# A change to a kernel

A Trainium2 kernel in raw Bass. Each change is traced through the code before it is run; then its result is given, and at the end why.

## The inputs

From the reference program:

~~~python
D_MODEL = 1024
BATCH = 1
SEQ = 256
DEPTH = 1
CHUNK = 64
LEFT_CHUNKS = 8
BAND = (LEFT_CHUNKS + 1) * CHUNK
N_HEADS = 8
HEAD_DIM = 64
ATTN_W = N_HEADS * HEAD_DIM
CONV_W = D_MODEL // 2
CONV_K = 3
MAX_REL_PAST = 256
NUM_REL = (CHUNK - 1) + MAX_REL_PAST + 1
PLE_DIM = 256
N_GROUPS = 4
EXPERTS_PER_GROUP = 8
N_EXPERTS = N_GROUPS * EXPERTS_PER_GROUP
TOP_K = 2
D_EXPERT = 512
BLK = 128
EPS = 1e-6
IN_WIDTHS = [ATTN_W, ATTN_W, ATTN_W, CONV_W, CONV_W, CONV_W, D_MODEL, D_MODEL]
IN_TOTAL = sum(IN_WIDTHS)
SPLITS = [int(v) for v in np.cumsum(IN_WIDTHS)[:-1]]
MEM_LEN = 256
NEG_INF = -1e30
BIG = 1e30
GLA_HEADS = 4
GLA_DK = 64
GLA_DV = 128
GLA_RANK = 16
GLA_TAU = 16.0
GLA_CHUNK = 64
NSA_HEADS = 8
NSA_KV_GROUPS = 2
NSA_HPG = NSA_HEADS // NSA_KV_GROUPS
NSA_DH = 64
CMP_BLOCK = 32
CMP_STRIDE = 16
CMP_HIDDEN = 128
SLC_BLOCK = 64
SLC_TOPK = 16
WINDOW = 512
Q_BLOCK = 128
REL_BUCKETS = 32
REL_MAX_DIST = 2048
XA_HEADS = 4
XA_DH = D_MODEL // XA_HEADS
PEER_HEADS = 8
def setup_inputs(seed=0):
    out = dict(first_inputs(seed))
    for name, value in second_inputs(seed + 1).items():
        if name != "x":
            out[name + "_2"] = value
    return out
def setup_inputs(seed=0):
    import zlib
    import numpy as np
    out = dict(_drawn_inputs(seed))
    spreads = {}
    factors = {'g_q': 4.453,
     'g_k': 8.0,
     'b_group': 4.688,
     'b_router': 6.493,
     'g_ple': 6.606,
     'b_ple_gate': 5.897,
     'norm_mix_2': 2.733,
     'gla_gate_b_2': 2.753,
     'gla_out_norm_2': 4.922,
     'cmp_pos_k_2': 8.0,
     'norm_xattn_2': 8.0,
     'norm_mem_2': 8.0,
     'norm_ffn_2': 23.2,
     'norm_final_2': 7.609,
     'cmp_pos_v_2': 2.942}
    for name, (base, spread) in spreads.items():
        noise = np.random.default_rng([zlib.crc32(name.encode()), seed]).standard_normal(out[name].shape)
        drawn = base * np.exp(spread * noise) if base else spread * noise
        out[name] = jnp.asarray(drawn.astype(out[name].dtype))
    for name, factor in factors.items():
        out[name] = (out[name] * factor).astype(out[name].dtype)
    return out
~~~

## The kernel

This version passes the check below. Parts that the changes do not touch are left out, as marked.

~~~python
from contextlib import ExitStack
import numpy as np
import concourse.bass as bass
from concourse import mybir
F32 = mybir.dt.float32
F32R = mybir.dt.float32r
U32 = mybir.dt.uint32
ALU = mybir.AluOpType
ACT = mybir.ActivationFunctionType
X = mybir.AxisListType.X
P = 128
T = 256
TT = T // P
D = 1024
KT = D // P
NEG = -1e30
EPS = 1e-6
HEADS = 8
DH = 64
# ... lines 20 to 27 left out
BATCHES = EXPERTS // BATCH
BUCKETS = 32
TAB = 512
N_CMP = 15
# ... lines 32 to 38 stand in the diff
DEPTH = 3
GROUPS = 8
TOPK = 16
NKEYS = 128
# ... lines 43 to 55 left out
def distance_buckets():
    n = np.arange(T)
    far = 16 + np.floor(np.log(np.maximum(n, 1) / 16.0) / np.log(128.0) * 16).astype(np.int64)
    bucket = np.where(n < 16, n, np.minimum(far, BUCKETS - 1))
# ... lines 60 to 62 left out
class Chain:
    def __init__(self, eng, sem):
        self.eng, self.sem, self.n = eng, sem, 0
    def __call__(self, ins):
        ins.then_inc(self.sem, 1)
# ... lines 68 to 86 left out
def lay_out(inputs):
# ... lines 88 to 91 left out
    for kind, slots in zip(("first", "later"), weight_slots()):
        packed = np.zeros((len(slots), P, SLOT), np.float32)
        for n, pieces in enumerate(slots):
            at = 0
# ... lines 96 to 105 left out
def build(nc, w, buckets, out):
    with ExitStack() as ctx:
        def sb(name, shape, dt=F32):
            return ctx.enter_context(nc.sbuf_tensor(name, shape, dt))
        sems = {}
        def S(name):
            if name not in sems:
                sems[name] = ctx.enter_context(nc.semaphore(name))
            return sems[name]
        bank = [ctx.enter_context(nc.psum_tensor(f"bank{i}", [P, 512], F32)) for i in range(8)]
        table_dram = nc.dram_tensor("distance_table", [HEADS, TAB], F32, kind="Internal")
        ident = sb("ident", [P, P])
        mirror = sb("mirror", [P, P])
        ones = sb("ones", [P, P])
        iota = sb("iota", [P, P])
        vecs = sb("vecs", [P, P])
        eps = sb("eps", [P, 1])
# ... lines 123 to 136 left out
        idx8 = sb("idx8", [P, TT, 16], U32)
        idx8f = sb("idx8f", [P, TT, 16])
        earlier = sb("earlier", [P, P])
        fullest = sb("fullest", [P, 1])
# ... lines 141 to 149 stand in the diff
        cmp_w2 = sb("cmp_w2", [P, 2, DH])
        pos_rows = sb("pos_rows", [SUB, 2, P])
        posT = sb("posT", [P, 2, SUB])
        cmp_h = sb("cmp_h", [P, 2, 2 * N_CMP])
        k_cmpT = sb("k_cmpT", [P, 2 * N_CMP])
        v_cmp = sb("v_cmp", [N_CMP, 2, DH])
        nsa_gate = sb("nsa_gate", [P, TT, 3 * HEADS])
        gla_stat = sb("gla_stat", [P, 3, TT * GLA_HEADS])
# ... lines 158 to 163 left out
        def piece(at, *shape):
            n = int(np.prod(shape))
            assert at + n <= ARENA, (at, shape)
            v = arena[:, at:at + n]
# ... lines 168 to 174 left out
        def scratch(at, *shape):
            return piece(SCR + at, *shape)
# ... lines 177 to 180 left out
        B0 = 3072
# ... lines 182 to 194 left out
        def part(name, at, *shape):
# ... lines 196 to 248 left out
        gqkT = scratch(B0, 4, T)
        gv = scratch(B0 + 1024, TT, 512)
        gr = scratch(B0 + 2048, TT, 512)
        loga = scratch(B0 + 3072, 2, T)
        bcum = scratch(B0 + 3584, 2, T)
        nqT = scratch(B0 + 4096, 4, T)
        kvT = scratch(B0 + 5120, 4, T)
# ... lines 256 to 266 stand in the diff
        bias_c = scratch(B0 + 12288, HEADS, T)
        dist_oh = scratch(B0 + 9728, T)
        dist_row = scratch(B0 + 10240, TAB)
        mem_tok = scratch(B0, TT, D)
# ... lines 271 to 279 left out
        tab_lo = [part(f"tab_lo_{r}", arena_at + 4 * (TABLE + D * r), D) for r in range(PR)]
        DT = TABLE + PR * D
        tab_hi = [part(f"tab_hi_{r}", arena_at + 4 * (DT + D * r), D) for r in range(HI)]
        x_hi = part("x_hi", arena_at + 4 * (DT + HI * D), KT, T)
# ... lines 284 to 288 left out
        e_hi = part("e_hi", arena_at + 4 * HOT, 2, T)
        e_lo = part("e_lo", arena_at + 4 * (HOT + 512), 2, T)
# ... lines 291 to 336 left out
        def phase_end(eng, key):
            phases[key] = phases.get(key, 0) + 1
            eng.drain().then_inc(S("phase"), 1)
            eng.wait_ge(S("phase"), 3 * phases[key])
        def units_block1():
            for qt in range(TT):
                for head in range(HEADS):
                    r, nb = DH * (head % 2), qt + 1
                    q0 = P * qt
                    yield dict(
                        q=[qT[r:r + DH, head // 2, q0:q0 + P]], k=[kT[r:r + DH, head // 2, 0:P * nb]], n=P * nb,
                        bias=[bias1[:, head, q0 - P * b:q0 - P * b + P] for b in range(nb)],
# ... lines 349 to 351 left out
        def units_nsa():
            for qt in range(TT):
                q0 = P * qt
                for head in range(HEADS):
                    r, g, nb = DH * (head % 2), head // 4, qt + 1
                    q = [nqT[r:r + DH, head // 2, q0:q0 + P]]
                    yield dict(
                        q=q, k=[k_cmpT[r:r + DH, N_CMP * g:N_CMP * g + N_CMP]], n=N_CMP,
                        bias=[bias_c[0:N_CMP, head, q0:q0 + P]], v=[[v_cmp[:, g, :]]],
                        gate=nsa_gate[:, qt, 3 * head:3 * head + 1], base=r, start=True, last=False, dest=None)
                    for b3 in range(2):
                        yield dict(
                            q=q, k=[dupT[r:r + DH, 2 * b3 + g, 0:P * nb]], n=P * nb,
                            bias=[bias_sw[:, head, q0 - P * b:q0 - P * b + P] for b in range(nb)],
# ... lines 366 to 434 left out
        def attention_dve(dve, at, units):
# ... lines 436 to 443 left out
            def norm(u):
# ... lines 445 to 450 left out
                if a["gate"] is None:
                    ins = nc.vector.tensor_scalar(probs(u)[:, 0:n], probs(u)[:, 0:n],
                                                  unit[:, 2, u % DEPTH:u % DEPTH + 1], None, ALU.mult)
                else:
                    ins = nc.vector.tensor_scalar(probs(u)[:, 0:n], probs(u)[:, 0:n],
# ... lines 456 to 474 left out
            def copy(u):
                nb, n = (units[u]["n"] + P - 1) // P, min(P, units[u]["n"])
                act.wait_ge(S("att_turns"), u0 + u + 1)
                if u >= 2:
                    act.wait_ge(S("att_values"), u0 + u - 1)
                nc.scalar.copy(att_pt[0:n, u % 2, 0:nb, :].rearrange("p b q -> p (b q)"),
                               bank[2 + u % 2][0:n, 0:P * nb]).then_inc(S("att_turned"), 1)
# ... lines 482 to 541 left out
        def project_tok(pe, tag, wv, kt, c0, cols, t, src, bias=None):
# ... lines 543 to 555 left out
        SPLIT = {"mix": range(0, 10), "mix2": range(LATE_AT + 5, LATE_AT + 9),
                 "mem": range(LATE_AT + 11, LATE_AT + 15),
                 "xa": range(LATE_AT + 15, LATE_AT + 17), "peer": range(LATE_AT + 19, LATE_AT + 21)}
        LAYERS = list(SPLIT)
# ... lines 560 to 577 left out
        def layer_act(act, tag, read, before=None):
# ... lines 579 to 635 left out
        def layer_tok(pe, tag, name, ports, s, bias=None):
# ... lines 637 to 667 left out
        def spread(ap, n):
            return ap.unsqueeze(len(ap.shape)).to_broadcast(list(ap.shape) + [n])
# ... lines 670 to 673 left out
        def _(pe):
# ... lines 675 to 904 left out
            for s in range(2):
                mm = nc.tensor.transpose(bank[6][:, SUB * s:SUB * s + SUB], pos_rows[:, s, :], ident[0:SUB, 0:SUB])
            mm.then_inc(S("pos_turned"), 1)
            pe.wait_ge(S("cmp_in_ready"), 2)
            for s in range(2):
                for i in range(SUB):
                    mm = nc.tensor.matmul(bank[2][:, 32 * s:32 * s + 2 * N_CMP], lhsT=cmp_w1[:, s, i, :],
                                          rhs=cmp_in[:, s, i, :, :].rearrange("p g n -> p (g n)"),
                                          start=i == 0, stop=i == SUB - 1)
            mm.then_inc(S("cmp_hidden"), 1)
            pe.wait_ge(S("cmp_gelu"), 1)
            for half in range(2):
                nc.tensor.matmul(bank[3][DH * half:DH * half + DH, 0:2 * N_CMP], lhsT=cmp_w2[:, 0, :],
                                 rhs=cmp_h[:, 0, :], start=True, stop=True)
            for g in range(2):
                mm = nc.tensor.matmul(bank[7][0:N_CMP, DH * g:DH * g + DH],
                                      lhsT=cmp_h[:, 1, N_CMP * g:N_CMP * g + N_CMP], rhs=cmp_w2[:, 1, :],
# ... lines 922 to 962 stand in the diff
            phase_end(pe, "pe")
            residual_pe(pe, "wout", LATE_AT + 9, catT)
            phase_end(pe, "pe")
# ... lines 966 to 984 left out
            for hh in range(PH):
                wait_nT(pe, "peer", 4)
                mm = nc.tensor.transpose(bank[hh // 4][:, P * (hh % 4):P * (hh % 4) + P],
                                         sk_rows[:, 2 * hh:2 * hh + 2, :].rearrange("p a d -> p (a d)"), ident[:, :])
# ... lines 989 to 993 left out
            for t in range(TT):
                for q in range(4):
                    for x in range(4):
                        hp = 2 * (4 * (q % 2) + x) + q // 2
                        rows = slice(DH * (hp % 2), DH * (hp % 2) + DH)
# ... lines 999 to 1030 left out
            def expert_out(u):
# ... lines 1032 to 1036 left out
                for x, (a, b) in enumerate(((e_hi, tab_hi[n % HI]), (e_lo, tab_hi[n % HI]), (e_hi, tab_lo[n % PR]))):
# ... lines 1038 to 1041 left out
                    for c in range(4):
                        mm = nc.tensor.matmul(bank[c][:, :], lhsT=a[:, u % 2, P * (c // 2):P * (c // 2) + P],
                                              rhs=b[:, 512 * (c % 2):512 * (c % 2) + 512],
                                              start=u == 0 and x == 0, stop=u == NKEYS - 1 and x == 2,
                                              skip_group_check=True)
# ... lines 1047 to 1057 left out
        def _(act):
# ... lines 1059 to 1084 left out
            def read_in1(q):
# ... lines 1086 to 1090 left out
                for m in (2 * q - 12, 2 * q - 11):
                    b = tile_in(act, ("in1", m))
                    dst = convT[:, m, :] if m < 12 else sigT[:, m - 12, :]
                    nc.scalar.activation(dst, b[:, 0:T], ACT.Identity if m < 12 else ACT.Sigmoid,
                                         bias=col("b_in", 12 + m)).then_inc(S("tile_read"), 1)
# ... lines 1096 to 1098 left out
            nc.scalar.activation(qk_stat[:, 1, :], qk_stat[:, 0, :], ACT.Sqrt, bias=eps[:, 0:1],
                                 scale=1.0 / DH).then_inc(S("qk_rms"), 1)
# ... lines 1101 to 1117 left out
            for t in range(TT):
                nc.scalar.activation(route[:, t, 12:16], route[:, t, 12:16], ACT.Exp,
                                     accum_out=route[:, t, 16:17]).then_inc(S("group_exp"), 1)
# ... lines 1121 to 1138 left out
            def rows_hi(e, half):
# ... lines 1140 to 1143 left out
                nc.scalar.activation(out_hi[:, 512 * half:512 * half + 512], bank[2 + half][:, :], ACT.Copy,
                                     scale=row_w[:, 0:1]).then_inc(S("out_hi"), 1)
# ... lines 1146 to 1211 left out
            nc.scalar.copy(pT[:, :, :].rearrange("p k t -> p (k t)"), bank[0][:, :]).then_inc(S("pT_ready"), 1)
# ... lines 1213 to 1218 left out
            act.sem_inc(S("gate_ready"), 1)
# ... lines 1220 to 1231 left out
            def read_front():
                for m in range(4):
                    b = tile_in(act, ("kv", m))
                    nc.scalar.copy(kvT[:, m, :], b[:, 0:T]).then_inc(S("tile_read"), 1)
                for s in range(2):
                    for t in range(TT):
                        b = tile_in(act, ("vsw", s, t))
                        nc.scalar.copy(v_sw[:, s, t, :], b[:, 0:P]).then_inc(S("tile_read"), 1)
# ... lines 1240 to 1243 left out
                nc.scalar.copy(glrT[:, :], b[0:16, 0:T]).then_inc(S("tile_read"), 1)
                act.wait_ge(S("tile_read"), tile_no[("glr", 0)] + 1)
                act.sem_inc(S("glr_ready"), 1)
            def read_in2(q):
                if q < 2:
                    for m in (2 * q, 2 * q + 1):
                        b = tile_in(act, ("gqk", m))
                        nc.scalar.activation(gqkT[:, m, :], b[:, 0:T], ACT.Copy, scale=0.125 if m < 2 else 1.0).then_inc(
                            S("tile_read"), 1)
                if q == 1:
                    for c in range(2):
                        b = tile_in(act, ("loga", c))
                        nc.scalar.activation(loga[:, c, :], b[:, 0:T], ACT.Identity,
                                             bias=col("gla_gate_b_2", c)).then_inc(S("tile_read"), 1)
                if q in (3, 5):
                    s = q // 2 - 1
                    for t in range(TT):
                        b = tile_in(act, ("gvr", s, t))
                        nc.scalar.activation((gv, gr)[s][:, t, :], b[:, :], (ACT.Copy, ACT.Silu)[s]).then_inc(
                            S("tile_read"), 1)
                if q >= 6:
                    for m in (2 * q - 12, 2 * q - 11):
                        b = tile_in(act, ("nq", m))
                        nc.scalar.activation(nqT[:, m, :], b[:, 0:T], ACT.Copy, scale=0.125).then_inc(S("tile_read"), 1)
            layer_act(act, "mix2", read_in2, read_front)
            act.wait_ge(S("tile_read"), tile_no[("loga", 1)] + 1)
            tmp = log_tmp
            chain(nc.scalar.activation(tmp, loga[:, :, :], ACT.Abs))
            chain(nc.scalar.activation(tmp, tmp, ACT.Exp, scale=-1.0))
# ... lines 1273 to 1283 stand in the diff
            act.wait_ge(S("cmp_out"), 1)
# ... lines 1285 to 1308 stand in the diff
                table_dram, T - (CMP_BLOCK - 1) - CMP_STRIDE * (N_CMP - 1), CMP_STRIDE, N_CMP, HEADS, TAB, T)).then_inc(S("bias2_in"), 16)
            attention_act(act, NSA, units_nsa())
            phase_end(act, "act")
            act.dma_start(mem_tok[:, :, :], w["mem_2"][0].rearrange("(t p) d -> p t d", p=P)).then_inc(S("mem_in"), 16)
# ... lines 1313 to 1315 left out
            def read_mem(q):
                if q < 4:
                    for m in (2 * q, 2 * q + 1):
                        b = tile_in(act, ("xk", m))
                        nc.scalar.copy(xkT[:, m, :], b[:, 0:T]).then_inc(S("tile_read"), 1)
                    return
                j = (q - 4) // 2
                for t in range(TT if q % 2 else 0):
                    b = tile_in(act, ("xv", j, t))
                    nc.scalar.copy(xv[:, t, 512 * j:512 * j + 512], b[:, :]).then_inc(S("tile_read"), 1)
# ... lines 1326 to 1328 left out
            def read_xq(q):
                for m in (2 * q, 2 * q + 1):
                    b = tile_in(act, ("xq", m))
                    nc.scalar.activation(xqT[:, m, :], b[:, 0:T], ACT.Copy, scale=1.0 / 16).then_inc(S("tile_read"), 1)
# ... lines 1333 to 1343 left out
            def read_pq(q):
                for m in (2 * q, 2 * q + 1):
                    b = tile_in(act, ("pq", m))
                    nc.scalar.copy(pqT[:, m, :], b[:, 0:T]).then_inc(S("tile_read"), 1)
# ... lines 1348 to 1355 left out
            def table_hi(n):
# ... lines 1357 to 1359 left out
                nc.scalar.copy(tab_hi[n % HI][:, :], tab[n % PR]).then_inc(S("table_hi"), 1)
            def gelu(t):
# ... lines 1362 to 1364 left out
                if done < T:
                    ins = nc.scalar.activation(gtab[:, t, done:T], src[:, done:T], ACT.Gelu_apprx_tanh)
                if done:
                    if times_gated[t] > 2:
                        act.wait_ge(S("tile_gated"), times_gated[t] - 2)
                    ins = nc.scalar.activation(fresh[:, t % 2, 0:done], src[:, 0:done], ACT.Gelu_apprx_tanh)
                ins.then_inc(S("expert_gelu"), 1)
            def scale_hot(g):
                act.wait_ge(S("hot_made"), g + 1)
                for tok in range(4):
                    v = hot[:, g % HOTS, 1, tok, :]
                    ins = nc.scalar.activation(v, v, ACT.Copy, scale=idxT[:, 2, 4 * g + tok:4 * g + tok + 1])
                ins.then_inc(S("hot_ready"), 1)
            def gate_ahead(g):
                act.wait_ge(S("gate_scores"), g + 1)
                t = tile_of[g] + 1
                if t < NKEYS:
                    nc.scalar.copy(gtab[:, t:NKEYS, 4 * g:4 * g + 4], gate_bank(g)[:, t:NKEYS, :]).then_inc(
# ... lines 1383 to 1425 left out
        def _(dve):
# ... lines 1427 to 1525 left out
            def one_hots(g):
                for x in range(2):
                    ins = nc.vector.tensor_tensor(
# ... lines 1529 to 1548 left out
            def rows_lo(e, half):
                dve.wait_ge(S("out_hi"), 2 * e + half + 1)
                cols = slice(512 * half, 512 * half + 512)
                nc.vector.scalar_tensor_tensor(out=out_lo[:, cols], in0=bank[2 + half][:, :], scalar=row_w[:, 0:1],
                                               in1=out_hi[:, cols].bitcast(F32), op0=ALU.mult,
                                               op1=ALU.subtract).then_inc(S("out_lo"), 1)
# ... lines 1555 to 1557 left out
            def hid_lo(e):
                dve.wait_ge(S("hid_hi"), e + 1)
                nc.vector.tensor_tensor(hidP[:, :, 1, :], hid.rearrange("p (f s) -> p f s", f=FT),
                                        hidP[:, :, 0, :].bitcast(F32), ALU.subtract).then_inc(S("hid_lo"), 1)
# ... lines 1562 to 1590 left out
            with dve.Else():
                with dve.Fori(0, EXPERTS // 2) as i:
                    for j in range(2):
# ... lines 1594 to 1598 left out
                        for c in range(4):
# ... lines 1600 to 1602 left out
                            nc.vector.scalar_tensor_tensor(out=hs, in0=bank[4 + c][:, :],
                                                           scalar=gatew[:, t, bass.ds(i * 2 + j, 1)], in1=hs,
                                                           op0=ALU.mult, op1=ALU.add).then_inc(S("moe_added"), 1)
# ... lines 1606 to 1608 left out
            for j in range(2):
                for t in range(TT):
# ... lines 1611 to 1615 left out
                    nc.vector.tensor_tensor(hs, hs, g, ALU.add)
# ... lines 1617 to 1621 left out
            chain(nc.vector.tensor_tensor(loga[:, :, :], loga[:, :, :], log_tmp, ALU.subtract))
            chain(nc.vector.tensor_scalar(loga[:, :, :], loga[:, :, :], 0.5 / 16.0, None, ALU.mult))
            for c in range(2):
                nc.vector.tensor_tensor_scan(bcum[:, c, :], loga[:, c, :], loga[:, c, :], 0.0, ALU.add, ALU.add)
# ... lines 1626 to 1631 stand in the diff
                for g in range(2):
                    for half in range(2):
                        rows = slice(DH * half, DH * half + DH)
                        kv = bank[s][rows, T * g:T * g + T].rearrange("p (n a) -> p a n", a=CMP_STRIDE)
                        for far in range(2):
                            ins = nc.vector.tensor_tensor(
# ... lines 1638 to 1721 stand in the diff
            phase_end(dve, "dve")
            residual_dve(dve, "wout")
            phase_end(dve, "dve")
            dve.wait_ge(S("mem_in"), 16)
# ... lines 1726 to 1750 left out
            def best_sums(n):
                t, hh = n // PH, n % PH
# ... lines 1753 to 1758 left out
            def key_indices(n):
# ... lines 1760 to 1769 left out
                for x in range(2):
                    hh = 2 * g + x
# ... lines 1772 to 1778 left out
            def table_lo(n):
                dve.wait_ge(S("table_hi"), n + 1)
                nc.vector.tensor_tensor(tab_lo[n % PR][:, :], tab[n % PR], tab_hi[n % HI][:, :].bitcast(F32),
                                        ALU.subtract).then_inc(S("table_lo"), 1)
            cvf = cv[:, :, :, :].rearrange("p t a k -> p (t a) k")
            def shift_gates():
                chain(nc.vector.tensor_copy(psum16[:, 1, :], cv[:, :, :, 0].rearrange("p t a -> p (t a)")))
                nc.vector.tensor_tensor(cvf, cvf, spread(psum16[:, 1, :], TOPK), ALU.subtract).then_inc(
                    S("gate_shifted"), 1)
            def norm_gates():
# ... lines 1789 to 1791 left out
                nc.vector.tensor_tensor(fin3[:, 2, :, :].rearrange("p t (a k) -> p (t a) k", k=TOPK), cvf,
                                        spread(psum16[:, 1, :], TOPK), ALU.mult).then_inc(S("peer_top"), 1)
            def make_hot(g):
# ... lines 1795 to 1798 left out
                nc.vector.tensor_tensor(hot[:, g % HOTS, :, :, :],
                                        iota[:, :].unsqueeze(1).unsqueeze(1).to_broadcast([P, 2, 4, P]),
                                        spread(idxT[:, 0:2, 4 * g:4 * g + 4], P), ALU.is_equal).then_inc(S("hot_made"), 1)
# ... lines 1802 to 1814 left out
            def expert_lo(u):
                dve.wait_ge(S("expert_hi"), u + 1)
                nc.vector.tensor_tensor(e_lo[:, u % 2, :], gtab[:, u, :], e_hi[:, u % 2, :].bitcast(F32),
                                        ALU.subtract).then_inc(S("expert_lo"), 1)
# ... lines 1819 to 1848 left out
            for c in range(4):
                hs = h[:, c // 2, 512 * (c % 2):512 * (c % 2) + 512]
                nc.vector.tensor_tensor(hs, hs, bank[c][:, :], ALU.add).then_inc(S("h_final"), 1)
# ... lines 1852 to 1854 left out
            chain(nc.vector.reciprocal(stat[:, 2, :], stat[:, 1, :]))
# ... lines 1856 to 1859 left out
        def _(pool):
            chain = Chain(pool, S("pool_chain"))
            nc.gpsimd.memset(eps[:, :], EPS)
            nc.gpsimd.memset(sel_dup[:, :, :], 0.0)
            nc.gpsimd.memset(modmask[:, :], 0.0)
            nc.gpsimd.memset(ident[:, :], 0.0)
            nc.gpsimd.memset(mirror[:, :], 0.0)
            chain(nc.gpsimd.memset(ones[:, :], 1.0))
            nc.gpsimd.iota(iota[:, :], pattern=[[1, P]], base=0, channel_multiplier=0,
                           allow_small_or_imprecise_dtypes=True)
            nc.gpsimd.affine_select(out=ident[:, :], in_=ident[:, :], compare_op=ALU.not_equal, fill=1.0, base=0,
# ... lines 1871 to 1892 stand in the diff
            def load(n, src):
                if n >= RING:
                    m = n - RING
# ... lines 1896 to 1943 left out
~~~

## The check

Each version is built for the chip and then run in the instruction-level simulator with its race detector on. The run must end, and the outputs must be finite and agree with the reference within bounds. A version can fail by a data race, a semaphore race, a deadlock, NaN or inf, wrong values, a read of memory that it has not written, or a refusal by the build. The simulator fills memory that was never written with NaN and refuses most reads of bytes that still belong to an earlier tile.

## Change 1, to the kernel above

~~~diff
--- before.py
+++ after.py
@@ -32,7 +32,8 @@
 CMP_STRIDE = 16
 CMP_BLOCK = 32
 SUB = 16
-NSUB = T // SUB
+FINE = 4
+LEVELS = (64, 16, 4)
 GLA_HEADS = 4
 XHEADS = 4
 PH = 8
@@ -141,9 +142,10 @@
         overfull = sb("overfull", [P, 1], mybir.dt.int32)
         gatew = sb("gatew", [P, TT, EXPERTS])
         sel_dup = sb("sel_dup", [P, 2, P])
-        modmask = sb("modmask", [P, P + SUB])
-        mask_prev = sb("mask_prev", [P, P])
-        mask_same = sb("mask_same", [P, P])
+        modmask = sb("modmask", [P, P + FINE])
+        mask_mid = sb("mask_mid", [P, P])
+        mask_fine = sb("mask_fine", [P, P])
+        mask_near = sb("mask_near", [P, P])
         w_glr = sb("w_glr", [P, KT, 16])
         glrT = sb("glrT", [16, T])
         gate_w2 = sb("gate_w2", [16, 256])
@@ -256,11 +258,24 @@
         v_sw = scratch(B0 + 6144, 2, TT, P)
         dupT = scratch(B0 + 6656, 4, T)
         catT = scratch(B0 + 7680, KT, T)
-        q_dec = scratch(B0 + 9728, 2, T)
-        gla_a = scratch(B0 + 10240, GLA_HEADS, 2, T)
-        diag = scratch(B0 + 12288, NSUB, SUB, SUB)
-        k_dec = scratch(0, 2, 2, T)
-        o_gla = scratch(1024, TT, 512)
+        q_dec = [scratch(B0 + 9728, 2, T), scratch(18368, 2, T), scratch(18880, 2, T)]
+        k_dec = scratch(0, 2, 3, 2 * T)
+        diag = scratch(B0 + 7680, 2 * T // FINE, FINE, FINE)
+        gla_a = scratch(B0 + 10240, 2, 4, P)
+        gla_far_a = scratch(B0 + 11264, 2, 2, P)
+        gla_tmp = scratch(B0 + 13824, 512)
+        gla_sq = scratch(0, 2, 4, P)
+        o_gla = scratch(B0 + 5120, TT, 512)
+        def decayed_q(v, level):
+            n = LEVELS[level]
+            return v[:, :, n:T].rearrange("p c (u i) -> p c u i", i=n)
+        def decayed_k(v, level, w):
+            n = LEVELS[level]
+            return v.rearrange("p c (a i) -> p c a i", i=4 * n)[:, :, :, 0:w * n]
+        def k_of(level, w):
+            return k_dec[:, level % 2, w - 1, :].rearrange("p (c t) -> p c t", c=2)
+        def band(v, delta):
+            return v.rearrange("p v t j -> p v (t j)")[:, :, FINE * delta:FINE * delta + 5 * (3 - delta) + 1:5]
         cmp_w1 = scratch(B0 + 10240, 2, SUB, P)
         cmp_in = scratch(B0 + 14336, 2, SUB, 2, N_CMP)
         bias_sw = scratch(B0 + 10240, HEADS, T)
@@ -922,41 +937,66 @@
                                       start=True, stop=True)
             mm.then_inc(S("cmp_out"), 1)
             phase_end(pe, "pe")
-            pe.wait_ge(S("q_dec_ready"), 2)
-            for u in range(NSUB):
+            def halves():
                 for c in range(2):
-                    pe.wait_ge(S("k_dec_ready"), 2 * u + c + 1)
                     for r in range(2):
-                        rows = slice(DH * r, DH * r + DH)
-                        for st in range(1 if u < NSUB // 2 else 2):
-                            mm = nc.tensor.matmul(bank[2 * c + r][:, T * st + SUB * u:T * st + SUB * u + SUB],
-                                                  lhsT=k_dec[rows, u % 2, c, P * st:P * st + P],
-                                                  rhs=q_dec[rows, c, SUB * u:SUB * u + SUB], start=True, stop=True)
-                    mm.then_inc(S("k_dec_used"), 1)
-            for n in range(4):
-                c, part = n // 2, n % 2
-                pe.wait_ge(S("diag_ready"), n + 1)
-                for r in range(2):
-                    rows = slice(DH * r, DH * r + DH)
-                    dv = diag[rows, 8 * part:8 * part + 8, :, :].rearrange("p u t j -> p (u t) j")
-                    for j in range(SUB):
-                        mm = nc.tensor.matmul(bank[4 + 2 * c + r][:, P * part:P * part + P], lhsT=modmask[rows, SUB - 1 - j:SUB - 1 - j + P],
-                                              rhs=dv[:, :, j], start=j == 0, stop=j == SUB - 1)
-                mm.then_inc(S("diag_used"), 1)
-            pe.wait_ge(S("gla_a_ready"), 1)
-            for t in range(TT):
-                for hh in range(GLA_HEADS):
-                    for st in range(t + 1):
-                        mm = nc.tensor.matmul(bank[t][:, P * hh:P * hh + P], lhsT=gla_a[:, hh, st, P * t:P * t + P],
-                                              rhs=gv[:, st, P * hh:P * hh + P], start=st == 0, stop=st == t)
-            mm.then_inc(S("gla_out"), 1)
-            pe.wait_ge(S("gla_normed"), 1)
-            for hh in range(GLA_HEADS):
-                for t in range(TT):
-                    at = T * (hh % 2) + P * t
-                    mm = nc.tensor.transpose(bank[2 + hh // 2][:, at:at + P], o_gla[:, t, P * hh:P * hh + P],
-                                             ident[:, :])
-            mm.then_inc(S("gla_turned"), 1)
+                        yield c, r, slice(DH * r, DH * r + DH)
+            def gla_far():
+                pe.wait_ge(S("q_dec_ready"), 1)
+                pe.wait_ge(S("k_dec_ready"), 3)
+                for at, w, st in ((0, 1, 0), (64, 3, 1), (128, 2, 0), (192, 3, 0)):
+                    for c, r, rows in halves():
+                        mm = nc.tensor.matmul(bank[r][:, T * c + at:T * c + at + 64],
+                                              lhsT=k_of(0, w)[rows, c, P * st:P * st + P],
+                                              rhs=q_dec[0][rows, c, 64 * w:64 * w + 64], start=True, stop=True)
+                mm.then_inc(S("gla_level"), 1)
+            def gla_near():
+                pe.wait_ge(S("diag_ready"), 1)
+                for j in range(FINE):
+                    for c, r, rows in halves():
+                        dv = diag[rows, 64 * c:64 * c + 64, :, :].rearrange("p v t j -> p (v t) j")
+                        mm = nc.tensor.matmul(bank[6 + r][:, T * c:T * c + T],
+                                              lhsT=modmask[rows, FINE - 1 - j:FINE - 1 - j + P],
+                                              rhs=dv[:, :, j], start=j == 0, stop=j == FINE - 1, skip_group_check=True)
+                mm.then_inc(S("gla_level"), 1)
+            def gla_blocks(level):
+                n = LEVELS[level]
+                pe.wait_ge(S("q_dec_ready"), level + 1)
+                pe.wait_ge(S("k_dec_ready"), 3 * level + 3)
+                def part_w(v, w):
+                    return v.rearrange("p (x w i) -> p x w i", w=4, i=n)[:, :, w, :]
+                for w in range(1, 4):
+                    for t in range(TT):
+                        for c, r, rows in halves():
+                            at = T * c + P * t
+                            mm = nc.tensor.matmul(part_w(bank[2 * level + r][:, at:at + P], w),
+                                                  lhsT=k_of(level, w)[rows, c, P * t:P * t + P],
+                                                  rhs=part_w(q_dec[level][rows, c, P * t:P * t + P], w), start=True,
+                                                  stop=True)
+                mm.then_inc(S("gla_level"), 1)
+            gla_far()
+            gla_near()
+            gla_blocks(1)
+            gla_blocks(2)
+            pe.wait_ge(S("gla_far_copied"), 2)
+            for r in range(2):
+                pe.wait_ge(S("gla_a_ready"), r + 1)
+                for c in range(2):
+                    dv = slice(P * (2 * c + r), P * (2 * c + r) + P)
+                    nc.tensor.matmul(bank[6 + r][:, P * c:P * c + P], lhsT=gla_a[:, r, 2 * c, :],
+                                     rhs=gv[:, 0, dv], start=True, stop=True)
+                    nc.tensor.matmul(bank[6 + r][:, T + P * c:T + P * c + P], lhsT=gla_far_a[:, r, c, :],
+                                     rhs=gv[:, 0, dv], start=True, stop=False)
+                    mm = nc.tensor.matmul(bank[6 + r][:, T + P * c:T + P * c + P], lhsT=gla_a[:, r, 2 * c + 1, :],
+                                          rhs=gv[:, 1, dv], start=False, stop=True)
+                mm.then_inc(S("gla_out"), 1)
+            for r in range(2):
+                pe.wait_ge(S("gla_normed"), r + 1)
+                for c in range(2):
+                    for t in range(TT):
+                        mm = nc.tensor.transpose(bank[2 + r][:, T * c + P * t:T * c + P * t + P],
+                                                 o_gla[:, t, P * (2 * c + r):P * (2 * c + r) + P], ident[:, :])
+                mm.then_inc(S("gla_turned"), 1)
             phase_end(pe, "pe")
             pe.wait_ge(S("bias2_in"), 32)
             attention_pe(pe, NSA, units_nsa())
@@ -1273,11 +1313,27 @@
             nc.scalar.activation(tmp, tmp, ACT.Ln, bias=1.0).then_inc(S("log_part"), 1)
             act.wait_ge(S("cmp_w1_in"), 32)
             phase_end(act, "act")
+            def q_exp(level):
+                act.wait_ge(S("q_diff"), level + 1)
+                v = q_dec[level][:, :, LEVELS[level]:T]
+                nc.scalar.activation(v, v, ACT.Exp).then_inc(S("q_exp"), 1)
+            def k_exp(level):
+                for w in range(1, 4):
+                    act.wait_ge(S("k_diff"), 3 * level + w)
+                    v = decayed_k(k_of(level, w), level, w)
+                    nc.scalar.activation(v, v, ACT.Exp).then_inc(S("k_exp"), 1)
+            q_exp(0)
             act.wait_ge(S("pos_turned"), 1)
             nc.scalar.copy(posT[:, :, :].rearrange("p s i -> p (s i)"), bank[6][:, 0:2 * SUB]).then_inc(S("pos_ready"), 1)
+            k_exp(0)
             act.wait_ge(S("dup_done"), 4)
             for s in range(2):
                 nc.scalar.copy(dupT[:, 2 * s:2 * s + 2, :].rearrange("p g t -> p (g t)"), bank[4 + s][:, :])
+            act.wait_ge(S("diag_diff"), 1)
+            nc.scalar.activation(diag[:, :, :, :], diag[:, :, :, :], ACT.Exp).then_inc(S("diag_exp"), 1)
+            q_exp(1)
+            k_exp(1)
+            q_exp(2)
             act.wait_ge(S("cmp_hidden"), 1)
             nc.scalar.activation(cmp_h[:, :, :], bank[2][:, 0:64].rearrange("p (s n) -> p s n", s=2)[:, :, 0:2 * N_CMP],
                                  ACT.Gelu_apprx_tanh).then_inc(S("cmp_gelu"), 1)
@@ -1285,24 +1341,19 @@
             nc.scalar.copy(k_cmpT[:, :], bank[3][:, 0:2 * N_CMP])
             nc.scalar.copy(v_cmp[:, :, :].rearrange("n g d -> n (g d)"), bank[7][0:N_CMP, 0:P])
             phase_end(act, "act")
-            for c in range(2):
-                act.wait_ge(S("q_diff"), c + 1)
-                nc.scalar.activation(q_dec[:, c, :], q_dec[:, c, :], ACT.Exp).then_inc(S("q_exp"), 1)
-            for u in range(NSUB):
-                for c in range(2):
-                    act.wait_ge(S("k_diff"), 2 * u + c + 1)
-                    nc.scalar.activation(k_dec[:, u % 2, c, :], k_dec[:, u % 2, c, :], ACT.Exp, scale=-1.0).then_inc(
-                        S("k_exp"), 1)
-            for n in range(4):
-                act.wait_ge(S("diag_diff"), n + 1)
-                d = diag[:, 8 * (n % 2):8 * (n % 2) + 8, :, :]
-                nc.scalar.activation(d, d, ACT.Exp).then_inc(S("diag_exp"), 1)
-            act.wait_ge(S("gla_out"), 1)
-            for t in range(TT):
-                nc.scalar.copy(o_gla[:, t, :], bank[t][:, :]).then_inc(S("o_gla_ready"), 1)
-            act.wait_ge(S("gla_squares"), 1)
-            nc.scalar.activation(gla_stat[:, 1, :], gla_stat[:, 0, :], ACT.Sqrt, bias=eps[:, 0:1],
-                                 scale=1.0 / P).then_inc(S("gla_rms"), 1)
+            k_exp(2)
+            act.wait_ge(S("gla_level"), 1)
+            for r in range(2):
+                nc.scalar.copy(gla_far_a[:, r, :, :], bank[r][:, :].rearrange("p (c t) -> p c t", c=2)[:, :, P:T]).then_inc(
+                    S("gla_far_copied"), 1)
+            for r in range(2):
+                act.wait_ge(S("gla_out"), r + 1)
+                for x in range(4):
+                    ins = nc.scalar.activation(gla_sq[:, r, x, :], bank[6 + r][:, P * x:P * x + P], ACT.Square,
+                                               accum_out=gla_stat[:, 0, 4 * r + x:4 * r + x + 1])
+                chain(ins)
+                nc.scalar.activation(gla_stat[:, 1, 4 * r:4 * r + 4], gla_stat[:, 0, 4 * r:4 * r + 4], ACT.Sqrt,
+                                     bias=eps[:, 0:1], scale=1.0 / P).then_inc(S("gla_rms"), 1)
             phase_end(act, "act")
             act.dma_start(bias_sw[:, :, :], toeplitz(table_dram, T - P + 1, 1, P, HEADS, TAB, T)).then_inc(S("bias2_in"), 16)
             act.dma_start(bias_c[0:N_CMP, :, :], toeplitz(
@@ -1626,6 +1677,46 @@
             cg = nsa_gate[:, 0, :].rearrange("p (a b) -> p a b", b=3)[:, :, 0]
             nc.vector.tensor_scalar(cg, cg, late_row[:, 0:1], None, ALU.mult)
             phase_end(dve, "dve")
+            def q_diff(level):
+                n = LEVELS[level]
+                nc.vector.tensor_tensor(decayed_q(q_dec[level], level), decayed_q(bcum, level),
+                                        spread(bcum[:, :, n - 1:T - n:n], n), ALU.subtract).then_inc(S("q_diff"), 1)
+            def k_diff(level):
+                n = LEVELS[level]
+                for w in range(1, 4):
+                    nc.vector.tensor_tensor(decayed_k(k_of(level, w), level, w),
+                                            spread(bcum[:, :, w * n - 1:T:4 * n], w * n),
+                                            decayed_k(bcum, level, w), ALU.subtract).then_inc(S("k_diff"), 1)
+            def q_product(level):
+                dve.wait_ge(S("q_exp"), level + 1)
+                v = q_dec[level][:, :, LEVELS[level]:T]
+                nc.vector.tensor_tensor(v, v, gqkT[:, 0:2, LEVELS[level]:T], ALU.mult).then_inc(S("q_dec_ready"), 1)
+            def k_product(level):
+                for w in range(1, 4):
+                    dve.wait_ge(S("k_exp"), 3 * level + w)
+                    v = decayed_k(k_of(level, w), level, w)
+                    nc.vector.tensor_tensor(v, v, decayed_k(gqkT[:, 2:4, :], level, w),
+                                            ALU.mult).then_inc(S("k_dec_ready"), 1)
+            def diag_diff():
+                b = bcum.rearrange("p c (v t) -> p (c v) t", t=FINE)
+                for delta in range(1, FINE):
+                    ins = nc.vector.tensor_tensor(band(diag, delta), b[:, :, delta:FINE], b[:, :, 0:FINE - delta],
+                                                  ALU.subtract)
+                ins.then_inc(S("diag_diff"), 1)
+            def diag_products():
+                dve.wait_ge(S("diag_exp"), 1)
+                kv = gqkT[:, 2:4, :].rearrange("p c (v j) -> p (c v) j", j=FINE)
+                qv = gqkT[:, 0:2, :].rearrange("p c t -> p (c t)")
+                chain(nc.vector.tensor_tensor(diag, diag, kv.unsqueeze(2).to_broadcast([P, 2 * T // FINE, FINE, FINE]),
+                                              ALU.mult))
+                flat = diag.rearrange("p v t j -> p (v t) j")
+                nc.vector.tensor_tensor(flat, flat, spread(qv, FINE), ALU.mult).then_inc(S("diag_ready"), 1)
+            chain(nc.vector.memset(k_dec[:, :, :, :], 0.0))
+            q_diff(0)
+            k_diff(0)
+            chain(nc.vector.memset(diag[:, :, :, :], NEG))
+            nc.vector.memset(band(diag, 0), 0.0)
+            diag_diff()
             dve.wait_ge(S("dup_done"), 2)
             dve.wait_ge(S("pos_ready"), 1)
             for s in range(2):
@@ -1638,84 +1729,56 @@
                                 cmp_in[rows, s, 8 * far:8 * far + 8, g, :], kv[:, half::2, far:far + N_CMP],
                                 spread(posT[rows, s, 8 * far:8 * far + 8], N_CMP), ALU.add)
                 ins.then_inc(S("cmp_in_ready"), 1)
+            q_diff(1)
+            k_diff(1)
+            q_diff(2)
+            q_product(0)
+            k_product(0)
+            diag_products()
+            q_product(1)
+            k_product(1)
+            q_product(2)
             phase_end(dve, "dve")
-            for c in range(2):
-                chain(nc.vector.tensor_copy(q_dec[:, c, 0:SUB], bcum[:, c, 0:SUB]))
-                nc.vector.tensor_tensor(q_dec[:, c, SUB:T].rearrange("p (u t) -> p u t", t=SUB),
-                                        bcum[:, c, SUB:T].rearrange("p (u t) -> p u t", t=SUB),
-                                        spread(bcum[:, c, SUB - 1:T - SUB:SUB], SUB), ALU.subtract).then_inc(
-                    S("q_diff"), 1)
-            for c in range(2):
-                dve.wait_ge(S("q_exp"), c + 1)
-                nc.vector.tensor_tensor(q_dec[:, c, :], q_dec[:, c, :], gqkT[:, c, :], ALU.mult).then_inc(
-                    S("q_dec_ready"), 1)
-            def k_diff(u):
-                for c in range(2):
-                    if u >= 2:
-                        dve.wait_ge(S("k_dec_used"), 2 * (u - 2) + c + 1)
-                    before = bcum[:, c, SUB * u - 1:SUB * u] if u else 0.0
-                    nc.vector.tensor_scalar(k_dec[:, u % 2, c, :], bcum[:, c, :], before, 0.0, ALU.subtract,
-                                            ALU.max).then_inc(S("k_diff"), 1)
-            k_diff(0)
-            for u in range(NSUB):
-                if u + 1 < NSUB:
-                    k_diff(u + 1)
-                for c in range(2):
-                    dve.wait_ge(S("k_exp"), 2 * u + c + 1)
-                    nc.vector.tensor_tensor(k_dec[:, u % 2, c, :], k_dec[:, u % 2, c, :], gqkT[:, 2 + c, :],
-                                            ALU.mult).then_inc(S("k_dec_ready"), 1)
-            def diag_views(n):
-                c, part = n // 2, n % 2
-                d = diag[:, 8 * part:8 * part + 8, :, :]
-                def by_key(v):
-                    return v[:, P * part:P * part + P].rearrange("p (u t) -> p u t", t=SUB).unsqueeze(2).to_broadcast(
-                        [P, NSUB // 2, SUB, SUB])
-                def by_query(v):
-                    return spread(v[:, P * part:P * part + P], SUB)
-                return c, d, d.rearrange("p u t j -> p (u t) j"), by_key, by_query
-            def diag_diff(n):
-                c, d, flat, by_key, by_query = diag_views(n)
-                if n >= 2:
-                    dve.wait_ge(S("diag_used"), n - 1)
-                chain(nc.vector.tensor_copy(d, by_key(bcum[:, c, :])))
-                chain(nc.vector.tensor_tensor(flat, by_query(bcum[:, c, :]), flat, ALU.subtract))
-                nc.vector.tensor_scalar(flat, flat, 0.0, None, ALU.min).then_inc(S("diag_diff"), 1)
-            def diag_products(n):
-                c, d, flat, by_key, by_query = diag_views(n)
-                dve.wait_ge(S("diag_exp"), n + 1)
-                chain(nc.vector.tensor_tensor(flat, flat, by_query(gqkT[:, c, :]), ALU.mult))
-                nc.vector.tensor_tensor(d, d, by_key(gqkT[:, 2 + c, :]), ALU.mult).then_inc(S("diag_ready"), 1)
-            diag_diff(0)
-            diag_diff(1)
-            diag_products(0)
-            diag_products(1)
-            for n in (2, 3):
-                diag_diff(n)
-                diag_products(n)
-            dve.wait_ge(S("diag_used"), 4)
-            dve.wait_ge(S("k_dec_used"), 2 * NSUB)
-            for hh in range(GLA_HEADS):
-                far, near = bank[hh], bank[4 + hh]
-                tmp = k_dec[:, 0, 0, 0:P]
-                nc.vector.tensor_copy(gla_a[:, hh, 0, P:T], far[:, P:T])
-                for t in range(TT):
-                    a = gla_a[:, hh, t, P * t:P * t + P]
-                    chain(nc.vector.tensor_tensor(a, far[:, T * t + P * t:T * t + P * t + P], mask_prev[:, :], ALU.mult))
-                    chain(nc.vector.tensor_tensor(tmp, near[:, P * t:P * t + P], mask_same[:, :], ALU.mult))
-                    chain(nc.vector.tensor_tensor(a, a, tmp, ALU.add))
-            dve.sem_inc(S("gla_a_ready"), 1)
-            dve.wait_ge(S("o_gla_ready"), TT)
-            og = o_gla[:, :, :].rearrange("p t (a d) -> p (t a) d", d=P)
-            sq = scratch(0, TT * GLA_HEADS, P)
-            chain(nc.vector.tensor_tensor(sq, og, og, ALU.mult))
-            nc.vector.tensor_reduce(gla_stat[:, 0, :], sq, X, ALU.add).then_inc(S("gla_squares"), 1)
-            dve.wait_ge(S("gla_rms"), 1)
-            chain(nc.vector.reciprocal(gla_stat[:, 2, :], gla_stat[:, 1, :]))
-            chain(nc.vector.tensor_tensor(og, og, spread(gla_stat[:, 2, :], P), ALU.mult))
-            nc.vector.tensor_tensor(o_gla[:, :, :], o_gla[:, :, :], gr[:, :, :], ALU.mult).then_inc(S("gla_normed"), 1)
-            dve.wait_ge(S("gla_turned"), 1)
-            for hh in range(GLA_HEADS):
-                nc.vector.tensor_scalar(catT[:, hh, :], bank[2 + hh // 2][:, T * (hh % 2):T * (hh % 2) + T],
+            dve.wait_ge(S("gla_level"), 1)
+            k_diff(2)
+            k_product(2)
+            def masked(level, r, mask):
+                n = LEVELS[level]
+                x = P // (4 * n)
+                tmp = gla_tmp[:, 0:384].rearrange("p (y x i) -> p y x i", y=4, i=3 * n)
+                chain(nc.vector.tensor_tensor(
+                    tmp, bank[2 * level + r][:, :].rearrange("p (y x i) -> p y x i", y=4, i=4 * n)[:, :, :, n:4 * n],
+                    mask[:, :].rearrange("p (x i) -> p x i", i=4 * n)[:, :, n:4 * n].unsqueeze(1).to_broadcast(
+                        [P, 4, x, 3 * n]), ALU.mult))
+                a = gla_a[:, r, :, :].rearrange("p y (x i) -> p y x i", i=4 * n)[:, :, :, n:4 * n]
+                chain(nc.vector.tensor_tensor(a, a, tmp, ALU.add))
+            dve.wait_ge(S("consts"), 2)
+            dve.wait_ge(S("gla_level"), 2)
+            for r in range(2):
+                a = gla_a[:, r, :, :]
+                chain(nc.vector.tensor_tensor(a, bank[6 + r][:, :].rearrange("p (y t) -> p y t", t=P),
+                                              mask_near[:, :].unsqueeze(1).to_broadcast([P, 4, P]), ALU.mult))
+                far = bank[r][:, :].rearrange("p (c x t) -> p c x t", c=2, x=4)[:, :, 0:2, :]
+                a = a.rearrange("p (c x) t -> p c x t", c=2)[:, :, :, 64:P]
+                chain(nc.vector.tensor_tensor(a, a, far, ALU.add))
+            for level, mask in ((1, mask_mid), (2, mask_fine)):
+                dve.wait_ge(S("gla_level"), level + 2)
+                for r in range(2):
+                    masked(level, r, mask)
+                    if level == 2:
+                        dve.sem_inc(S("gla_a_ready"), 1)
+            for r in range(2):
+                dve.wait_ge(S("gla_rms"), r + 1)
+                at = slice(4 * r, 4 * r + 4)
+                chain(nc.vector.reciprocal(gla_stat[:, 2, at], gla_stat[:, 1, at]))
+                og = o_gla[:, :, :].rearrange("p t (c x d) -> p t c x d", c=2, x=2)[:, :, :, r, :]
+                chain(nc.vector.tensor_tensor(og, bank[6 + r][:, :].rearrange("p (t c d) -> p t c d", t=TT, c=2),
+                                              spread(gla_stat[:, 2, at].rearrange("p (t c) -> p t c", c=2), P), ALU.mult))
+                nc.vector.tensor_tensor(og, og, gr[:, :, :].rearrange("p t (c x d) -> p t c x d", c=2, x=2)[:, :, :, r, :],
+                                        ALU.mult).then_inc(S("gla_normed"), 1)
+            for r in range(2):
+                dve.wait_ge(S("gla_turned"), r + 1)
+                nc.vector.tensor_scalar(catT[:, r:GLA_HEADS:2, :], bank[2 + r][:, :].rearrange("p (c t) -> p c t", c=2),
                                         col("gla_out_norm_2", 0), None, ALU.mult)
             phase_end(dve, "dve")
             attention_dve(dve, NSA, units_nsa())
@@ -1871,22 +1934,27 @@
                                     pattern=[[-1, P]], channel_multiplier=1)
             nc.gpsimd.affine_select(out=mirror[:, :], in_=mirror[:, :], compare_op=ALU.not_equal, fill=1.0, base=1 - P,
                                     pattern=[[1, P]], channel_multiplier=1)
-            nc.gpsimd.memset(modmask[:, SUB - 1::SUB], 1.0)
+            nc.gpsimd.memset(modmask[:, FINE - 1::FINE], 1.0)
             for g in range(2):
                 d = sel_dup[:, g, :].rearrange("p (a b) -> p a b", a=2)
                 nc.gpsimd.affine_select(out=d, in_=d, compare_op=ALU.not_equal, fill=1.0, base=-DH * g,
                                         pattern=[[0, 2], [-1, DH]], channel_multiplier=1)
-            nc.gpsimd.affine_select(out=mask_prev[:, :].rearrange("p (u t) -> p u t", t=SUB),
-                                    in_=ones[:, :].rearrange("p (u t) -> p u t", t=SUB), compare_op=ALU.is_gt, fill=0.0,
-                                    base=0, pattern=[[SUB, P // SUB], [0, SUB]], channel_multiplier=-1)
             nc.gpsimd.affine_select(out=earlier[:, :], in_=ones[:, :], compare_op=ALU.is_gt, fill=0.0, base=0,
                                     pattern=[[1, P]], channel_multiplier=-1)
-            chain(nc.gpsimd.affine_select(out=mask_same[:, :], in_=ones[:, :], compare_op=ALU.is_ge, fill=0.0, base=0,
-                                          pattern=[[1, P]], channel_multiplier=-1))
-            nc.gpsimd.tensor_tensor(mask_same[:, :], mask_same[:, :], mask_prev[:, :], ALU.subtract)
             chain(nc.gpsimd.affine_select(out=late_row[:, :], in_=ones[:, 0:1], compare_op=ALU.is_ge, fill=0.0,
                                           base=-(CMP_BLOCK - 1), pattern=[[0, 1]], channel_multiplier=1))
             nc.gpsimd.memset(bias1[0:64, :, 0:64], NEG)
+            pool.drain().then_inc(S("consts"), 1)
+            for m, n in ((mask_mid, LEVELS[1]), (mask_fine, LEVELS[2])):
+                chain(nc.gpsimd.affine_select(out=m[:, :].rearrange("p (u t) -> p u t", t=n),
+                                              in_=ones[:, :].rearrange("p (u t) -> p u t", t=n), compare_op=ALU.is_gt,
+                                              fill=0.0, base=0, pattern=[[n, P // n], [0, n]], channel_multiplier=-1))
+            chain(nc.gpsimd.affine_select(out=mask_near[:, :], in_=ones[:, :], compare_op=ALU.is_ge, fill=0.0, base=0,
+                                          pattern=[[1, P]], channel_multiplier=-1))
+            for m, n in ((mask_mid, 4 * LEVELS[1]), (mask_fine, 4 * LEVELS[2]), (mask_near, FINE)):
+                v = m[:, :].rearrange("p (u t) -> p u t", t=n)
+                nc.gpsimd.affine_select(out=v, in_=v, compare_op=ALU.is_ge, fill=0.0, base=0,
+                                        pattern=[[-n, P // n], [0, n]], channel_multiplier=1)
             pool.drain().then_inc(S("consts"), 1)
         @block.sync
         def _(sp):
~~~

### Trace

1. Hunks in order.
   - Constants: `NSUB` goes; `FINE = 4` and `LEVELS = (64, 16, 4)` arrive.
   - Masks: `modmask` becomes [P,132]; `mask_mid`, `mask_fine` and `mask_near` are new.
   - Scratch: `q_dec` becomes three buffers, `k_dec` [2,3,512], `diag` [128,4,4]. `gla_a`, `gla_far_a`, `gla_tmp`, `gla_sq` and `o_gla` are new, moved or reshaped.
   - PE: far, near and two block levels in banks 0 to 7, then outputs in banks 6/7 and transposes in banks 2/3.
   - ACT: exponentials move partly into the compression phase; far copies and Square with accumulation are added.
   - DVE: differences, products, masking and normalisation are rewritten.
   - Pool: three masks, with a second increment of `consts`.

2. Scratch ranges, in floats.
   - `k_dec` 0..3072, `gqkT` 3072..4096, `gv` to 5120, `gr` to 6144, `bcum` 6656..7168.
   - `o_gla` 8192..9216 (over `kvT`), `diag` 10752..12800 (over `catT`), `q_dec[0]` 12800..13312.
   - `gla_a` 13312..14336, `gla_far_a` to 14848, `gla_tmp` 16896..17408: all over `cmp_w1` (13312..17408).
   - `cmp_in` 17408..18368, then `q_dec[1]` to 18880 and `q_dec[2]` to 19392.
   
   Does anything written in the compression phase hit `cmp_w1`, `cmp_in` or `kvT`? Early writes touch only `k_dec`, `diag` and `q_dec`, which are disjoint from these. The overlapping buffers are written after the next `phase_end`. The `ARENA` value and the scratch base lines are left out.

3. Slices.
   - `bcum[:, :, n - 1:T - n:n]` gives 3, 15 and 63 entries for n = 64, 16, 4, equal to (256-n)/n.
   - `decayed_k` for level 1, w=2 is [P,2,4,32]; `bcum[:, :, 31:256:64]` has 4 entries spread by 32.
   - `band(diag, 1)` picks 4, 9, 14, which are (t,j) = (1,0), (2,1), (3,2), against `b[1:4]-b[0:3]`. For delta 3 it picks 12 only.
   
   Free dimensions never exceed three, and the shapes agree.

4. Is anything read unwritten? `chain(memset(k_dec, 0.0))` covers both slots. Level 2 reuses slot 0 and leaves finite level-0 values outside its decayed parts; `mask_fine` removes their products. `q_dec` is read only from index n upward (w from 1). `masked` reads columns n:4n of each 4n group, all written by w=1..3. Far fills all four 64-column pieces per c. NEG entries of `diag` become 0 under Exp. No unwritten read appears.

5. Ordering.
   - Slot 0 is rewritten by `k_diff(2)` after `dve.wait_ge(S("gla_level"), 1)`, set by the last far matmul; the Trainium skill's TensorE page has matmuls completing in program order.
   - `k_dec_ready` reaches 6 before the phase end and 9 after `k_product(2)`; PE asks for 3, 6, 9.
   - `q_dec_ready` reaches 3.
   - DVE's `pos_ready` needs ACT past `q_exp(0)`, which needs only the first `q_diff`. No cycle forms.
   - The output matmuls overwrite banks 6/7 after `gla_a_ready`, which follows the chained near reads.
   - `gla_sq` overwrites `k_dec` slot 0 only after `gla_out`. Transposes into banks 2/3 follow `gla_normed`.

6. Can ACT and DVE meet on banks 0/1? ACT copies `bank[r][..., P:T]` after `k_exp(2)`; DVE reads `bank[r]` for `far` with no wait on `gla_far_copied`. Both are reads, so no value changes hands, but the PSUM page counts two engines' reads of one bank and quadrant as a collision. On DVE, the last `k_product` and a 512-column near multiply come first, while ACT needs two 256-column copies. An overlap is unlikely in time, though nothing orders the pair. It remains a lesser risk.

7. Masks on Pool. `mask_mid` keeps s < 16u, then s >= 64u'; `mask_near` keeps s <= t and s >= 4u. Each first write is chained before the in-place select. DVE waits `consts` at 2, the second drain. `late_row` and the `bias1` memset precede the first drain.

8. Near matmuls. `modmask[rows, 3-j:3-j+128]` has ones where m%4 == j, so step j contributes only keys s with s%4 == j and adds zeros elsewhere. The four j values must therefore accumulate. The order is `for j in range(FINE): for c, r, rows in halves():`, into `bank[6 + r][:, T * c:T * c + T]` with `start=j == 0`.

   Trace bank 6 (r=0):
   - j=0, c=0: start, columns 0:256 written, their bits set.
   - j=0, c=1: start, columns 256:512.

   Does the second start touch the first half? The PSUM page says a start clears the bits over the whole 2 KiB bank in every quadrant written. The bank is [P,512] float32, exactly 2 KiB, and both outputs cover all 128 partitions. So the bits of columns 0:256 are cleared while the data stays.
   - j=1, c=0: no start, bits clear, so the output overwrites columns 0:256 and sets the bits. The j=0 sums are replaced by zeros at rows s%4 == 0.
   - j=1, c=1: bits set, adds.
   - j=2 and j=3: both halves add.

   Final state: c=1 is complete; c=0 has lost every key s%4 == 0. Bank 7 does the same.

9. Could `skip_group_check=True` save this? As its name says, it skips a check; the start flags still execute. In `expert_out` each bank holds one full-width group, so that use does not share a bank. The removed diag code ran all j for one half before the next half's start, so its clear came after the sums were finished.

10. Effect. `gla_a[:, r, 0:2, :]` (heads 0 and 1) lacks the near term for keys 0, 4, 8, and so on. Query t=4v loses its own key, and t=4v+1..4v+3 lose key 4v. For t=0 there is no other key, so both heads' output rows become 0 where the reference normalises a nonzero vector to unit rms. The far, mid and fine levels cover only keys before the 4-block, so nothing restores the term. Values stay finite: eps guards the Sqrt.

11. Remaining places. In the output stage each group in bank 6+r opens and closes before the next start: (start, stop), then start True followed directly by start False. Those clears do no harm. Stat columns 4r+2t+c match the "(t c)" views, and `catT[:, r:GLA_HEADS:2, :]` matches head 2c+r.

12. Weighing. The lost near sums occur on every schedule and reach the output through the gate, `wout` and the residual. The unordered reads of banks 0/1 are only a possible conflict. The forecast is a completed run whose finite outputs disagree with the reference.

Verdict before the run: it gives wrong values (chance of passing: 9 in 100).

### Result

The version failed with a data race.

~~~text
PsumBankConflict: PSUM bank conflict (core 0): DVE READ(bank0) and the earlier Activation READ(bank0) both use PSUM bank 0, partitions 0-31, and nothing orders them: the earlier instruction is Activation instruction #729 and engine DVE is only synchronized with Activation instructions through #728.
Prior Instruction I-15683 : ACT TensorCopy wait:S[gla_level]>=1 out=[dt.float32@arena_set+38912:[[47360, 128], [1, 256]]] in=[dt.float32@bank0_set+128:[[512, 128], [256, 2], [1, 128]]]  update:S[gla_far_copied]++1
Current Instruction I-19433 : DVE TensorTensor wait:S[dve_chain]>=92 out=[dt.float32@arena_set+37952:[[47360, 128], [128, 4], [1, 64]]] in=[dt.float32@arena_set+37952:[[47360, 128], [128, 4], [1, 64]], dt.float32@bank0_set:[[512, 128], [256, 2], [1, 128]]] op=AluOpType.add  update:S[dve_chain]++1
~~~

## Trying a fix

Step 6 found this: I-15683, ACT's copy from `bank0_set+128`, and I-19433, DVE's `far` add from `bank0_set`, are unordered; bank 1 repeats it. DVE must wait for `gla_far_copied`. Step 8's bit-clearing second start in banks 6 and 7 is mended too, by finishing each half first.

~~~diff
--- before.py
+++ after.py
@@ -953,7 +953,7 @@
             def gla_near():
                 pe.wait_ge(S("diag_ready"), 1)
-                for j in range(FINE):
-                    for c, r, rows in halves():
-                        dv = diag[rows, 64 * c:64 * c + 64, :, :].rearrange("p v t j -> p (v t) j")
+                for c, r, rows in halves():
+                    dv = diag[rows, 64 * c:64 * c + 64, :, :].rearrange("p v t j -> p (v t) j")
+                    for j in range(FINE):
                         mm = nc.tensor.matmul(bank[6 + r][:, T * c:T * c + T],
                                               lhsT=modmask[rows, FINE - 1 - j:FINE - 1 - j + P],
@@ -1761,4 +1761,5 @@
                 far = bank[r][:, :].rearrange("p (c x t) -> p c x t", c=2, x=4)[:, :, 0:2, :]
                 a = a.rearrange("p (c x) t -> p c x t", c=2)[:, :, :, 64:P]
+                dve.wait_ge(S("gla_far_copied"), r + 1)
                 chain(nc.vector.tensor_tensor(a, a, far, ALU.add))
             for level, mask in ((1, mask_mid), (2, mask_fine)):
~~~

ACT increments `gla_far_copied` after each copy, and its copies need only `gla_level` at 1 and DVE's earlier `k_diff(2)`, so the new waits close no cycle. With `j` innermost, the second half's start clears only finished sums, and `mm` still ends on the last near matmul. Counts and space do not change. The remaining risk is a later conflict or wrong value that the first stop hid, which seems smaller than the chance of passing. Chance of passing: 85 in 100.

The patched version passed the check.

The run confirms that the patched version passes, though not on a chip. The two waits add the missing order and cure the conflict, giving up the overlap of each bank's copy and add. The loop swap gives up alternating halves for each `j`; no run tested that hunk alone. "clears only finished sums" is wrong: the start clears `has_written` bits, and the sums stay. The printed code shows no further place to mend.

## Why change 1 failed

The deciding rule, from the message and equally from the Trainium skill's PSUM page, is that two engines' accesses to one bank and quadrant need an order, even when both are reads of different columns. Before the change ACT read banks 0 and 1 only after `gla_out`, which followed DVE's `gla_a_ready` and so its last read of `far`.

On a chip the page reports `PSUM_COLLISION` and mostly wrong data for ScalarE and VectorE reads that overlap in time. Nothing in the failing version prevents overlap; whether these two would meet was not run.

The trace in hindsight. Step 6 found the exact pair and the missing wait, then shelved it: "An overlap is unlikely in time, though nothing orders the pair. It remains a lesser risk." Estimated durations were allowed to stand in for order, although the check includes a race detector. Step 12 repeated the mistake by ranking the pair as merely possible: for the detector a missing order is certain, and it stops the run at the DVE add, before outputs are compared. The printed waits alone showed this.

Steps 8 to 10 describe a separate fault that follows from the PSUM page. The message neither confirms nor refutes it, and the passing run does not either, because the patched version mends it together with the first. With `j` innermost, all four values of one half are summed before the next start in that bank, so the clear does no harm even with `skip_group_check=True` kept.

To carry over. When a change makes two engines access one PSUM bank in the same 32-partition quadrant, look for an order between the two accesses, even when both are reads of disjoint columns. Do not accept estimated timing in its place.
